# A change to a kernel

A Trainium2 kernel in raw Bass. Each change is traced through the code before it is run; then its result is given, and at the end why.

## The inputs

From the reference program:

~~~python
D_MODEL = 1024
BATCH = 1
SEQ = 2048
DEPTH = 1
DEC_BATCH = 8
DEC_SEQ = 1
PAST_LEN = 16384
PAGE_SIZE = 128
MIX_DIM = D_MODEL
CONV_DIM = MIX_DIM // 2
CONV_W = 3
MLSTM_DIM = MIX_DIM - CONV_DIM
MLSTM_HEADS = 4
MLSTM_DQK = MLSTM_DIM // MLSTM_HEADS
MLSTM_DV = MLSTM_DIM // MLSTM_HEADS
MLSTM_CHUNK = 64
N_MEM = 256
X_HEADS = 4
X_HEAD_DIM = D_MODEL // X_HEADS
D_FF = -(-8 * D_MODEL // (3 * 256)) * 256
IN_DIM = 3 * CONV_DIM + 4 * MLSTM_DIM + 2 * MLSTM_HEADS
EPS = 1e-6
kernel_name = 'hymba_conv_mlstm_memxattn_step'
_drawn_inputs = setup_inputs
def setup_inputs(seed: int = 0) -> dict:
    key = jax.random.key(seed)
    ks = jax.random.split(key, 32)
    nrm = jax.random.normal
    f = jnp.float32
    b_in = 0.02 * nrm(ks[10], (DEPTH, IN_DIM), f)
    b_in = b_in.at[:, -MLSTM_HEADS:].add(jnp.linspace(3.0, 6.0, MLSTM_HEADS, dtype=f))
    return {
        'x_prompt': nrm(ks[0], (BATCH, SEQ, D_MODEL), f),
        'x_sample': nrm(ks[1], (DEC_BATCH, DEC_SEQ, D_MODEL), f),
        'mem_prompt': nrm(ks[2], (BATCH, N_MEM, D_MODEL), f),
        'state_conv': nrm(ks[3], (DEPTH, DEC_BATCH, CONV_W - 1, CONV_DIM), f),
        'state_mlstm_C': 0.3 * nrm(ks[4], (DEPTH, DEC_BATCH, MLSTM_HEADS, MLSTM_DV, MLSTM_DQK), f),
        'state_mlstm_n': 0.3 * nrm(ks[5], (DEPTH, DEC_BATCH, MLSTM_HEADS, MLSTM_DQK), f),
        'state_mlstm_m': nrm(ks[6], (DEPTH, DEC_BATCH, MLSTM_HEADS), f),
        'cache_mem_k': nrm(ks[7], (DEPTH, DEC_BATCH, N_MEM, X_HEADS, X_HEAD_DIM), f),
        'cache_mem_v': nrm(ks[8], (DEPTH, DEC_BATCH, N_MEM, X_HEADS, X_HEAD_DIM), f),
        'g_mix': 1.0 + 0.02 * nrm(ks[9], (DEPTH, D_MODEL), f),
        'w_in': nrm(ks[11], (DEPTH, D_MODEL, IN_DIM), f) * D_MODEL ** -0.5,
        'b_in': b_in,
        'conv_w': nrm(ks[12], (DEPTH, CONV_W, CONV_DIM), f) * CONV_W ** -0.5,
        'g_mh': 1.0 + 0.02 * nrm(ks[13], (DEPTH, MLSTM_DIM), f),
        'w_out': nrm(ks[14], (DEPTH, MIX_DIM, D_MODEL), f) * MIX_DIM ** -0.5,
        'g_cross': 1.0 + 0.02 * nrm(ks[15], (DEPTH, D_MODEL), f),
        'g_mem': 1.0 + 0.02 * nrm(ks[16], (DEPTH, D_MODEL), f),
        'w_xq': nrm(ks[17], (DEPTH, D_MODEL, X_HEADS * X_HEAD_DIM), f) * D_MODEL ** -0.5,
        'w_xkv': nrm(ks[18], (DEPTH, D_MODEL, 2 * X_HEADS * X_HEAD_DIM), f) * D_MODEL ** -0.5,
        'w_xo': nrm(ks[19], (DEPTH, X_HEADS * X_HEAD_DIM, D_MODEL), f) * (X_HEADS * X_HEAD_DIM) ** -0.5,
        'g_ffn': 1.0 + 0.02 * nrm(ks[20], (DEPTH, D_MODEL), f),
        'w_gu': nrm(ks[21], (DEPTH, D_MODEL, 2 * D_FF), f) * D_MODEL ** -0.5,
        'w_down': nrm(ks[22], (DEPTH, D_FF, D_MODEL), f) * D_FF ** -0.5,
        'g_final': 1.0 + 0.02 * nrm(ks[23], (D_MODEL,), f),
    }
def setup_inputs(seed=0):
    import zlib
    import numpy as np
    out = dict(_drawn_inputs(seed))
    spreads = {}
    factors = {'g_mh': 8.0, 'g_cross': 8.0, 'g_mem': 2.854, 'g_ffn': 4.813, 'g_final': 2.893}
    for name, (base, spread) in spreads.items():
        noise = np.random.default_rng([zlib.crc32(name.encode()), seed]).standard_normal(out[name].shape)
        drawn = base * np.exp(spread * noise) if base else spread * noise
        out[name] = __import__('jax').numpy.asarray(drawn.astype(out[name].dtype))
    for name, factor in factors.items():
        out[name] = (out[name] * factor).astype(out[name].dtype)
    return out
~~~

## The kernel

This version passes the check below. Parts that the changes do not touch are left out, as marked.

~~~python
from contextlib import ExitStack
import numpy as np
import concourse.bass as bass
from concourse import mybir
F32 = mybir.dt.float32
F32R = mybir.dt.float32r
ALU = mybir.AluOpType
ACT = mybir.ActivationFunctionType
AX = mybir.AxisListType
P = 128
D = 1024
KT = D // P
SEQ = 2048
NDEC = 8
BLOCKS = 4
TOK = SEQ // BLOCKS
DEC = NDEC // BLOCKS
W = TOK + DEC
GROUPS = [(0, 258), (258, W - 258)]
HEADS = 4
NMEM = 256
MT = NMEM // P
CHUNK = 128
CH = TOK // CHUNK
FF = 2816
FFG = [8, 7, 7]
EPS = 1e-6
KSCALE = P ** -0.5
XSCALE = 256 ** -0.5
MASKED = -1e30
G_KV = 16
O_GATE = 0
O_HEAD = 2
PER_HEAD = 7
O_OUT = O_HEAD + HEADS * PER_HEAD
O_XQ = O_OUT + KT
O_XO = O_XQ + KT
O_FF = []
_o = O_XO + KT
for _n in FFG:
    O_FF.append(_o)
    _o += 2 * _n + KT
G_BLK = _o
G_ALL = G_KV + BLOCKS * G_BLK
C_BIN = 0
C_NBO = 28
C_BK = 32
C_GI, C_GF = 36, 37
C_CW = 38
C_GMH = 50
C_GMIX, C_GCROSS, C_GMEM, C_GFFN, C_GFIN = 54, 62, 70, 78, 86
C_EPS = 94
NCST = 96
STEPS = {"v_gate": 14, "v_head": 28, "v_att": 12}
class Steps:
    def __init__(self, eng, sem, base, name, per):
        self.eng, self.sem, self.base, self.n, self.name, self.per = eng, sem, base, 0, name, per
    def __call__(self, ins):
        ins.then_inc(self.sem, 1)
        self.n += 1
    def settle(self):
        self.eng.wait_ge(self.sem, self.base + self.n)
    def end(self):
        if self.per != self.n:
            raise ValueError(f"{self.name}: {self.n} steps, declared {self.per}")
class Gemm:
    def __init__(self, half, k=0):
        self.half, self.k = half + k // 2, k % 2
    def at(self, k):
        return Gemm(self.half, self.k + k)
    @property
    def slot(self):
        return self.k
    @property
    def twice(self):
        return self.half * 4 + 2 * self.k
def trunk(nc, x_blk, mem_x, w_kv, w_st, cst_d, mats_d, st_conv, st_c, st_n, st_m, kc_d, vc_d,
          y, o_pconv, o_pc, o_pm, o_mk, o_mv, o_sconv, o_sc, o_sn, o_sm, rows_d):
    with ExitStack() as ctx:
        def sb(name, shape, dt=F32):
            return ctx.enter_context(nc.sbuf_tensor(name, shape, dt))
        def sem(name):
            return ctx.enter_context(nc.semaphore(name))
        def one(ap):
            return ap.rearrange("o p c -> (o p) c")
# ... lines 86 to 118 left out
        def cut(which, n, reset_to=None):
            if reset_to is not None:
                cursor[which] = reset_to
            a = cursor[which]
            cursor[which] = a + n
            t = big if which == "big" else work
            return t[:, a:a + n]
        qf, kf, vf, of = (cut("big", W) for _ in range(4))
# ... lines 127 to 144 left out
        hraw = cut("work", W)
        hsq = cut("work", W)
# ... lines 147 to 167 left out
        gb = ctx.enter_context(nc.psum_tensor("gb", [P, 4, 512], F32))
        ta = ctx.enter_context(nc.psum_tensor("ta", [P, 2, 512], F32))
        tb = ctx.enter_context(nc.psum_tensor("tb", [P, 512], F32))
        td = ctx.enter_context(nc.psum_tensor("td", [P, 512], F32))
        def sems(names):
            return [sem(n) for n in names.split()]
        cst_loaded, memx_loaded, xnext_loaded, x_loaded, set_up = sems(
# ... lines 175 to 179 left out
        ssq_done, ln_done, r_done = sems("ssq_done ln_done r_done")
        v_gate, v_head, v_att, v_dec, v_ffn = sems("v_gate v_head v_att v_dec v_ffn")
        a_gate, a_head = sems("a_gate a_head")
        gate_i, ls_done, rows_pre, rows_exp, rows_stored = sems("gate_i ls_done rows_pre rows_exp rows_stored")
        bc_loaded, bc_used, c_loaded, n_loaded, st_stored = sems("bc_loaded bc_used c_loaded n_loaded st_stored")
        bias_done, acol_t, acol_done, e_pre, e_done = sems("bias_done acol_t acol_done e_pre e_done")
        t_done, ktv_done, w_done, vs_done, qg_done = sems("t_done ktv_done w_done vs_done qg_done")
        n_done, nd_evac, state_done = sems("n_done nd_evac state_done")
        td_done, dk_done, dvs_done, dupd_done, dstate_done, dn_done, dnd_evac = sems(
            "td_done dk_done dvs_done dupd_done dstate_done dn_done dnd_evac")
        h_done, hsq_done, hn_done, hr_done, sig_pre = sems("h_done hsq_done hn_done hr_done sig_pre")
        conv_bias, yc_done, yh_done, y_hi, y_lo = sems("conv_bias yc_done yh_done y_hi y_lo")
        cache_loaded, kvh_done, s_done, mx_done, exp_done, p_done, pt_done, pt_evac = sems(
            "cache_loaded kvh_done s_done mx_done exp_done p_done pt_done pt_evac")
        pv_done, o_hi, o_lo, qd_done, do_hi, do_lo = sems("pv_done o_hi o_lo qd_done do_hi do_lo")
        ds_done, ds_evac, dst_done, dmx_done, dexp_done, dp_done, dpt_done, dpt_evac, dpv_done = sems(
            "ds_done ds_evac dst_done dmx_done dexp_done dp_done dpt_done dpt_evac dpv_done")
        dp_seen = sem("dp_seen")
        e_ffn, h_ffn, hid_hi, hid_lo = sems("e_ffn h_ffn hid_hi hid_lo")
        y_ready, y_stored, out_stored, vt_done, vt_evac, kv_stored = sems(
            "y_ready y_stored out_stored vt_done vt_evac kv_stored")
        m_stored, mdec_loaded, cvin_loaded, cv_stored = sems("m_stored mdec_loaded cvin_loaded cv_stored")
        def g_head(b, j, u):
            return Gemm(b * (G_BLK // 2) + j * PER_HEAD + (G_KV + O_HEAD) // 2, u * PER_HEAD)
        def g_blk(b, off, j=0):
            return Gemm(b * (G_BLK // 2) + j + (G_KV + off) // 2)
        def read_out(eng, g):
            eng.wait_ge(evacuated, g.twice + 6)
        def tile(t, e, n=1):
            return t[:, bass.ds(e, 1), :].rearrange("p o c -> p (o c)")
# ... lines 210 to 230 left out
        def _(pool):
            with pool.Fori(0, G_ALL // 2 + 1, 1) as j:
                for i in range(2):
                    pool.wait_ge(w_hi_done, j * 2 + i + 1)
                    pool.tensor_tensor(w_lo[:, i, :], w_raw[:, i, :], w_hi[:, i, :].bitcast(F32),
                                       ALU.subtract).then_inc(w_lo_done, 1)
        @block.tensor
        def _(pe):
# ... lines 239 to 249 left out
            def gemm(g, hi, lo, kts=KT, kwait=None, after=(None, None)):
                pe.wait_ge(w_lo_done, g.half * 2 + g.k + 1)
                for n, (col, wd) in enumerate(GROUPS):
                    group(g, n, col, wd, hi, lo, kts, kwait)
                    if after[n]:
                        after[n]()
            def sumsq(acc, banks, width=W):
                parts = GROUPS if width == W else [(0, width)]
                for bank, (col, wd) in zip(banks, parts):
                    mm = pe.matmul(bank[:, 0:wd], ones, acc[:, col:col + wd], start=True, stop=True)
                mm.then_inc(ssq_done, 1)
# ... lines 261 to 280 left out
            with pe.Fori(0, BLOCKS, 1) as b:
# ... lines 282 to 286 left out
                with pe.Fori(0, 2, 1) as j:
                    for u in range(2):
                        hd = b * 4 + j * 2 + u
                        def acols():
                            pe.wait_ge(rows_pre, b + 1)
                            pe.wait_ge(hr_done, hd + 1)
                            for c in range(CH):
                                t = pe.transpose(td[:, c * P:(c + 1) * P], a_row[:, c * P:(c + 1) * P], ident)
                            t.then_inc(acol_t, 1)
                        def t_part(c):
                            bank = ta[:, c % 2, :]
                            if c == 0:
                                pe.wait_ge(bias_done, hd * 3 + 3)
                            if c >= 2:
                                pe.wait_ge(ktv_done, hd * CH + (c - 1))
# ... lines 302 to 324 left out
                        def tdec():
                            pe.wait_ge(ktv_done, hd * CH + 3)
                            pe.wait_ge(w_done, hd * CH + 3)
                            for i in range(DEC):
                                pe.transpose(ta[0:1, 0, i * 256:i * 256 + P], kf[:, TOK + i:TOK + i + 1], ident)
                                t = pe.transpose(ta[0:1, 0, i * 256 + P:i * 256 + 2 * P],
                                                 vf[:, TOK + i:TOK + i + 1], ident)
                            t.then_inc(td_done, 1)
                        def dupd():
                            pe.wait_ge(dvs_done, hd + 1)
                            pe.wait_ge(acol_done, hd + 1)
                            for i in range(DEC):
                                mm = pe.matmul(td[:, i * 256:(i + 1) * 256], dk[0:1, i, 0:P], dvs[0:1, i, :],
                                               start=True, stop=True)
                            mm.then_inc(dupd_done, 1)
                        def dnum():
                            pe.wait_ge(dstate_done, hd + 1)
                            pe.wait_ge(state_done, hd * 5 + 5)
                            for i in range(DEC):
                                q1 = qf[:, TOK + i:TOK + i + 1]
                                pe.matmul(tb[:, i:i + 1], ds_dec[:, i, 0:P], q1, start=True, stop=True)
                                mm = pe.matmul(tb[:, DEC + i:DEC + i + 1], ds_dec[:, i, P:2 * P], q1,
                                               start=True, stop=True)
                            mm.then_inc(dn_done, 1)
                        def hnorm():
                            pe.wait_ge(hsq_done, hd * 2 + 2)
                            pe.wait_ge(dnd_evac, hd + 1)
                            pe.matmul(td[:, 0:GROUPS[0][1]], ones, hsq[:, 0:GROUPS[0][1]], start=True, stop=True)
                            pe.matmul(tb[:, 0:GROUPS[1][1]], ones, hsq[:, GROUPS[1][0]:W],
                                      start=True, stop=True).then_inc(hn_done, 1)
                        g = g_head(b, j, u)
                        for i in range(3):
# ... lines 357 to 383 left out
                    def ptrans(hd, ts):
                        for t in ts:
                            pe.wait_ge(p_done, hd * 4 + (t + 1))
                            if t >= 2:
                                pe.wait_ge(pt_evac, hd * 4 + (t - 1))
                            for mt in range(MT):
                                m = pe.transpose((tb, td)[t % 2][:, mt * P:(mt + 1) * P],
                                                 prob[:, t, mt * P:(mt + 1) * P], ident)
                            m.then_inc(pt_done, 1)
                    def pv(hd):
                        pe.wait_ge(pt_evac, hd * 4 + 4)
                        for dt, bank in enumerate((td[:, :], ta[:, 0, :])):
                            for mt in range(MT):
                                mm = pe.matmul(bank, vh[:, mt, dt * P:(dt + 1) * P], prob_t[:, mt, :],
                                               start=(mt == 0), stop=(mt == MT - 1))
                            mm.then_inc(pv_done, 1)
# ... lines 400 to 463 left out
        def _(act):
            act.preload_act_table_set("natural_log_exp_and_others")
            def w_high(g):
                s = g.slot
                act.wait_ge(w_loaded[s], g.half * 16 + 32)
                act.wait_ge(group_done, g.twice + 2)
                act.activation(w_hi[:, s, :], w_raw[:, s, :], ACT.Copy).then_inc(w_hi_done, 1)
            def col(c):
                return cst[:, c:c + 1]
            def dyn(c, e):
                return cst[:, bass.ds(e + c, 1)]
            def rnorm(r, banks, index, width=W):
                act.wait_ge(ssq_done, index + 1)
                parts = GROUPS if width == W else [(0, width)]
                for bank, (c, wd) in zip(banks, parts):
                    a = act.activation(lnt[:, c:c + wd], bank[:, 0:wd], ACT.Ln, scale=1.0 / D, bias=col(C_EPS))
                a.then_inc(ln_done, 1)
                act.wait_ge(ln_done, index + 1)
                act.activation(r[:, 0:width], lnt[:, 0:width], ACT.Exp, scale=-0.5).then_inc(r_done, 1)
            act.wait_ge(cst_loaded, 32)
            act.wait_ge(memx_loaded, 16)
            for k in range(KT):
                act.activation(xn_hi[:, k, 0:NMEM], memx[:, k, :], ACT.Copy, scale=col(C_GMEM + k)).then_inc(mix_hi, 1)
                act.wait_ge(mix_acc, k + 1)
                act.activation(sq_mix[:, 0:NMEM], memx[:, k, :], ACT.Square).then_inc(mix_sq, 1)
            for i in range(2):
                act.wait_ge(w_loaded[i], 16)
# ... lines 491 to 507 left out
            for k in range(KT):
                act.activation(xn_hi[:, k, :], x_next[:, k, :], ACT.Copy, scale=col(C_GMIX + k)).then_inc(mix_hi, 1)
                act.wait_ge(mix_acc, 9 + k + 1)
                act.activation(sq_mix[:], x_next[:, k, :], ACT.Square).then_inc(mix_sq, 1)
            act.wait_ge(kv_stored, 32)
            with act.Fori(0, BLOCKS, 1) as b:
# ... lines 514 to 519 left out
                read_out(act, g)
                act.activation(gi, gi, ACT.Identity, bias=col(C_GI)).then_inc(gate_i, 1)
                w_high(g.at(1))
                read_out(act, g.at(1))
# ... lines 524 to 529 left out
                st.settle()
                act.activation(gt1, gt1, ACT.Ln, bias=1.0).then_inc(ls_done, 1)
                st.end()
                act.wait_ge(rows_pre, b + 1)
                act.activation(rows[:, W:2 * W + DEC], rows[:, W:2 * W + DEC], ACT.Exp)
                act.activation(rows[:, 2 * W + DEC:], rows[:, 2 * W + DEC:], ACT.Exp, scale=-1.0).then_inc(rows_exp, 1)
                act.wait_ge(rows_exp, b + 1)
                act.dma_start(rows_d, rows[0:P:32, :]).then_inc(rows_stored, 16)
                act.dma_start(one(o_sm[bass.ds(b, 1)]), m_deco[:]).then_inc(m_stored, 16)
                act.wait_ge(y_stored, b * 16 + 16)
                act.dma_start(x[:], one(x_blk[bass.ds(b, 1)]).rearrange("p (k c) -> p k c", k=KT)).then_inc(x_loaded, 16)
                act.wait_ge(rows_stored, b * 16 + 16)
                with act.Fori(0, 2, 1) as j:
                    for u in range(2):
                        h = j * 2 + u
                        hd = b * 4 + j * 2 + u
                        g = g_head(b, j, u)
                        act.wait_ge(bc_used, hd + 1)
                        act.dma_start(bc, rows_d[bass.ds(h, 1), :].to_broadcast([P, 3 * W + DEC])).then_inc(bc_loaded, 16)
                        act.wait_ge(st_stored, hd * 32 + 32)
                        act.dma_start(ds_dec[:, :, 0:P], one(st_c[bass.ds(hd, 1)]).rearrange("p (s c) -> p s c", s=DEC)).then_inc(c_loaded, 16)
                        act.dma_start(n_dec, one(st_n[bass.ds(hd, 1)])).then_inc(n_loaded, 16)
                        w_high(g.at(0))
                        read_out(act, g.at(0))
                        act.activation(qf, qf, ACT.Identity, bias=dyn(C_BIN + u * 7, j * 14)).then_inc(bias_done, 1)
                        w_high(g.at(1))
                        read_out(act, g.at(1))
                        act.activation(kf, kf, ACT.Identity, scale=KSCALE, bias=dyn(C_BK + u, j * 2)).then_inc(bias_done, 1)
                        w_high(g.at(2))
                        read_out(act, g.at(2))
                        act.activation(vf, vf, ACT.Identity, bias=dyn(C_BIN + u * 7 + 2, j * 14)).then_inc(bias_done, 1)
                        act.wait_ge(acol_t, hd + 1)
                        act.activation(a_col.rearrange("p c h -> p (c h)"),
                                       td[:, :].rearrange("p (i r) -> p i r", r=32)[:, :, 0], ACT.Copy).then_inc(acol_done, 1)
                        act.wait_ge(acol_done, hd + 1)
                        act.wait_ge(e_pre, hd + 1)
                        for c in range(CH):
                            act.activation(emat[:, c * P:(c + 1) * P], emat[:, c * P:(c + 1) * P], ACT.Exp,
                                           bias=a_col[:, c, bass.ds(h, 1)]).then_inc(e_done, 1)
                        w_high(g.at(3))
                        def ktv_evac(c):
                            act.wait_ge(t_done, hd * CH + (c + 1))
                            if c >= 2:
                                act.wait_ge(n_done, hd * CH + (c - 1))
                            act.activation(ktv[:, c % 2, 0:2 * P], ta[:, c % 2, 0:2 * P], ACT.Copy).then_inc(ktv_done, 1)
                        def nd(c):
                            act.wait_ge(n_done, hd * CH + (c + 1))
                            act.activation(numden[:, :, c * P:(c + 1) * P],
                                           tb[:, 0:2 * P].rearrange("p (a c) -> p a c", a=2), ACT.Copy).then_inc(nd_evac, 1)
                        ktv_evac(0)
                        ktv_evac(1)
                        read_out(act, g.at(3))
                        act.activation(of, of, ACT.Exp, scale=-1.0, bias=dyn(C_NBO + u, j * 2)).then_inc(sig_pre, 1)
                        nd(0)
                        ktv_evac(2)
                        w_high(g.at(4))
                        read_out(act, g.at(4))
                        act.activation(cgb, cgb, ACT.Identity, bias=dyn(C_BIN + u * 7 + 4, j * 14)).then_inc(conv_bias, 1)
                        nd(1)
                        ktv_evac(3)
                        nd(2)
                        act.wait_ge(td_done, hd + 1)
                        act.activation(dk[0:1, :, 0:2 * P], ta[0:1, 0, :].rearrange("p (s c) -> p s c", s=DEC),
                                       ACT.Copy).then_inc(dk_done, 1)
                        w_high(g.at(5))
                        read_out(act, g.at(5))
                        act.activation(cgc, cgc, ACT.Identity, bias=dyn(C_BIN + u * 7 + 5, j * 14)).then_inc(conv_bias, 1)
                        nd(3)
                        act.wait_ge(h_done, hd * 3 + 1)
                        act.activation(hsq[:, 0:3 * P], hraw[:, 0:3 * P], ACT.Square).then_inc(hsq_done, 1)
                        act.wait_ge(dn_done, hd + 1)
                        act.activation(numden[:, :, TOK:W], tb[:, 0:2 * DEC].rearrange("p (a c) -> p a c", a=2),
                                       ACT.Copy).then_inc(dnd_evac, 1)
                        act.wait_ge(h_done, hd * 3 + 3)
                        act.activation(hsq[:, 3 * P:W], hraw[:, 3 * P:W], ACT.Square).then_inc(hsq_done, 1)
                        w_high(g.at(6))
                        read_out(act, g.at(6))
                        act.activation(chc, chc, ACT.Identity, bias=dyn(C_BIN + u * 7 + 6, j * 14)).then_inc(conv_bias, 1)
                        act.wait_ge(hn_done, hd + 1)
                        for bank, (c, wd) in zip((td, tb), GROUPS):
                            a = act.activation(hr[:, c:c + wd], bank[:, 0:wd], ACT.Ln, scale=1.0 / P, bias=col(C_EPS))
                        a.then_inc(a_head, 1)
                        act.wait_ge(a_head, hd + 1)
                        act.activation(hr, hr, ACT.Exp, scale=-0.5).then_inc(hr_done, 1)
                        act.wait_ge(yc_done, hd + 1)
                        act.activation(tile(act_hi, h), yc, ACT.Copy).then_inc(y_hi, 1)
                        act.wait_ge(yh_done, hd + 1)
                        act.activation(tile(act_hi, h + 4), hraw, ACT.Copy).then_inc(y_hi, 1)
                        act.dma_start(one(o_sc[bass.ds(hd, 1)]).rearrange("p (s c) -> p s c", s=DEC), ds_dec[:, :, 0:P]).then_inc(st_stored, 16)
                        act.dma_start(one(o_sn[bass.ds(hd, 1)]), n_dec).then_inc(st_stored, 16)
                act.wait_ge(y_lo, b * 8 + 8)
                act.dma_start(one(o_sconv[bass.ds(b, 1)]), cv_out[:].rearrange("p a b c -> p (a b c)")).then_inc(cv_stored, 16)
                act.dma_start(kc, one(kc_d[bass.ds(b, 1)]).rearrange("p (i m) -> p i m", m=NMEM)).then_inc(cache_loaded, 16)
                act.dma_start(vc, one(vc_d[bass.ds(b, 1)]).rearrange("p (i d) -> p i d", d=D)).then_inc(cache_loaded, 16)
                def res_tile(g, e, use, gain):
                    act.wait_ge(res_acc, b * 27 + e + (use * 9 + 1))
                    read_out(act, g)
                    if gain is not None:
                        act.activation(tile(xn_hi, e), tile(x, e), ACT.Copy, scale=dyn(gain, e)).then_inc(res_hi, 1)
                    act.activation(sq_res[:], tile(x, e), ACT.Square).then_inc(res_sq, 1)
                with act.Fori(0, KT // 2, 1) as j:
                    for i in range(2):
                        g = g_blk(b, O_OUT, j).at(i)
                        w_high(g)
                        res_tile(g, j * 2 + i, 0, C_GCROSS)
                rnorm(r_res, (ta[:, 0, :], ta[:, 1, :]), b * 4 + 2)
                act.wait_ge(st_stored, b * (32 * HEADS) + 32 * (HEADS + 1))
                with act.Fori(0, 2, 1) as j:
                    def kv_head(hd, h):
                        act.wait_ge(o_lo, hd * 2 + 1)
                        act.activation(kh, mem_kt[:, bass.ds(h * 2, 2), :], ACT.Copy)
                        act.activation(vh, mem_v[:, :, bass.ds(h * 256, 256)], ACT.Copy).then_inc(kvh_done, 1)
                    def soft(hd):
                        for t in range(4):
                            act.wait_ge(mx_done, hd * 2 + (t // 2 + 1))
                            act.activation(prob[:, t, :], ta[:, t // 2, (t % 2) * 256:(t % 2) * 256 + 256], ACT.Exp,
                                           scale=XSCALE, bias=mx[:, t, 1:2], accum_out=mx[:, t, 2:3]).then_inc(exp_done, 1)
                    def pt(hd):
                        for t in range(4):
                            act.wait_ge(pt_done, hd * 4 + (t + 1))
                            act.activation(prob_t[:, :, t * P:(t + 1) * P],
                                           (tb, td)[t % 2][:, 0:256].rearrange("p (m c) -> p m c", m=MT),
                                           ACT.Copy).then_inc(pt_evac, 1)
                    def out_high(hd, h):
                        for dt, bank in enumerate((td[:, :], ta[:, 0, :])):
                            act.wait_ge(pv_done, hd * 2 + (dt + 1))
                            act.activation(act_hi[:, bass.ds(h * 2 + dt, 1), 0:TOK].rearrange("p o c -> p (o c)"), bank,
                                           ACT.Copy).then_inc(o_hi, 1)
                    h0 = j * 2
                    hd0 = b * 4 + j * 2
                    g = g_blk(b, O_XQ, j * 2)
                    w_high(g.at(0))
                    w_high(g.at(1))
                    kv_head(hd0, h0)
                    soft(hd0)
                    w_high(g.at(2))
                    pt(hd0)
                    w_high(g.at(3))
                    out_high(hd0, h0)
                    kv_head(hd0 + 1, h0 + 1)
# ... lines 670 to 689 left out
                for gr, size in enumerate(FFG):
                    with act.Fori(0, size, 1) as f:
                        g = g_blk(b, O_FF[gr], f)
                        w_high(g)
                        read_out(act, g)
                        act.activation(et, gt, ACT.Exp, scale=-1.0).then_inc(e_ffn, 1)
                        w_high(g.at(1))
                        act.wait_ge(h_ffn, b * 22 + f + (fo + 1))
# ... lines 698 to 701 left out
                    with act.Fori(0, KT // 2, 1) as j:
                        for i in range(2):
                            g = g_blk(b, O_FF[gr] + 2 * size, j).at(i)
                            w_high(g)
                            if gr == len(FFG) - 1:
                                e = j * 2 + i
                                res_tile(g, e, 2, None)
                                act.wait_ge(mix_acc, b * 9 + e + 19)
                                act.activation(tile(xn_hi, e), tile(x_next, e), ACT.Copy, scale=dyn(C_GMIX, e)).then_inc(mix_hi, 1)
                                act.activation(sq_mix[:], tile(x_next, e), ACT.Square).then_inc(mix_sq, 1)
                rnorm(r_res, (ta[:, 0, :], ta[:, 1, :]), b * 4 + 4)
                act.wait_ge(y_ready, b * 8 + 8)
# ... lines 714 to 725 left out
        def _(v):
            def col(c):
                return cst[:, c:c + 1]
            def dyn(c, e):
                return cst[:, bass.ds(e + c, 1)]
            v.sem_inc(evacuated, 4)
            for s, n in ((hr_done, 1), (o_lo, 1), (bc_used, 1), (y_stored, 16), (m_stored, 16), (cv_stored, 16),
                         (st_stored, 32)):
                v.sem_inc(s, n)
            v.memset(acc_mix[:], 0.0).then_inc(mix_acc, 1)
            for t, val in ((d0[:], 0.0), (state[:], 0.0), (carry[:], 0.0), (m_st[:], 0.0)):
                v.memset(t, val).then_inc(set_up, 1)
            v.wait_ge(cst_loaded, 32)
            nbias = [(C_NBO + h, C_BIN + 7 * h + 3, -1.0) for h in range(HEADS)]
            nbias += [(C_BK + h, C_BIN + 7 * h + 1, KSCALE) for h in range(HEADS)]
            for dst, src, f in nbias:
                v.tensor_scalar(col(dst), col(src), f, None, ALU.mult).then_inc(set_up, 1)
            v.wait_ge(set_up, 4 + len(nbias))
            def prep(src, k, gain, hi, lo, hi_sem, hi_count, lo_sem):
                v.wait_ge(hi_sem, hi_count)
                v.scalar_tensor_tensor(out=lo, in0=src, scalar=gain, in1=hi, op0=ALU.mult,
                                       op1=ALU.subtract).then_inc(lo_sem, 1)
            def add_sq(acc, sq, sq_sem, count, acc_sem, acc_count, width=W):
                v.wait_ge(sq_sem, count)
                v.wait_ge(acc_sem, acc_count)
                v.tensor_tensor(acc[:, 0:width], acc[:, 0:width], sq[:, 0:width], ALU.add).then_inc(acc_sem, 1)
            v.wait_ge(memx_loaded, 16)
            for k in range(KT):
# ... lines 754 to 770 left out
            def evac_one(g, n, f):
                v.wait_ge(group_done, g.twice + (n + 1))
                c, wd = GROUPS[n]
                f(slice(c, c + wd), gb[:, 2 * g.slot + n, 0:wd]).then_inc(evacuated, 1)
            def evac(g, f):
                for n in range(2):
                    evac_one(g, n, f)
            def scaled(dst, r):
                return lambda c, ps: v.tensor_tensor(dst[:, c], ps, r[:, c], ALU.mult)
            with v.Fori(0, BLOCKS, 1) as b:
                st = Steps(v, v_gate, b * STEPS["v_gate"], "v_gate", STEPS["v_gate"])
# ... lines 782 to 809 left out
                v.tensor_tensor(rows[:, W:W + TOK].rearrange("p (c l) -> p c l", c=CH),
                                m_st[:, 0:CH].rearrange("p (c o) -> p c o", o=1).to_broadcast([P, CH, P]),
                                rows[:, 0:TOK].rearrange("p (c l) -> p c l", c=CH), ALU.subtract).then_inc(rows_pre, 1)
                v.wait_ge(rows_pre, b + 1)
                st(v.tensor_copy(m_st[:, 0:1], m_st[:, CH:CH + 1]))
                st.end()
                with v.Fori(0, 2, 1) as j:
                    for u in range(2):
# ... lines 818 to 821 left out
                        st = Steps(v, v_head, hd * per, "v_head", per)
# ... lines 823 to 826 left out
                        v.tensor_tensor(emat.rearrange("p (c l) -> p c l", c=CH),
                                        maskneg.rearrange("p (o l) -> p o l", o=1).to_broadcast([P, CH, P]),
                                        bc[:, 0:TOK].rearrange("p (c l) -> p c l", c=CH), ALU.subtract).then_inc(e_pre, 1)
                        evac(g.at(2), scaled(vf, r_mix))
                        v.wait_ge(bias_done, hd * 3 + 1)
                        v.tensor_tensor(qg[:, 0:TOK], qf[:, 0:TOK], bc[:, W:W + TOK], ALU.mult).then_inc(qg_done, 1)
                        evac(g.at(3), scaled(of, r_mix))
                        def wv(c):
                            s = c % 2
                            last = emat[:, c * P + P - 1:c * P + P]
                            v.wait_ge(ktv_done, hd * CH + (c + 1))
                            v.wait_ge(e_done, hd * CH + (c + 1))
                            v.tensor_tensor(w_sb[:, s, :], ta[:, s, 2 * P:3 * P], emat[:, c * P:(c + 1) * P],
                                            ALU.mult).then_inc(w_done, 1)
                            v.tensor_scalar(vs_sb[:, s, :], ktv[:, s, P:3 * P], last, None, ALU.mult).then_inc(vs_done, 1)
                        def update(c):
                            decay = bc[:, W + c * P + P - 1:W + c * P + P]
                            v.wait_ge(nd_evac, hd * CH + (c + 1))
                            v.wait_ge(state_done, hd * 5 + (c + 1))
                            v.scalar_tensor_tensor(out=ws, in0=ws, scalar=decay, in1=tb[:, 2 * P:4 * P],
                                                   op0=ALU.mult, op1=ALU.add).then_inc(state_done, 1)
                        def h_cols(c0, c1):
                            num, den = numden[:, 0, c0:c1], numden[:, 1, c0:c1]
                            st(v.scalar_tensor_tensor(out=den, in0=den, scalar=-1.0, in1=den, op0=ALU.mult, op1=ALU.max))
                            st.settle()
                            st(v.tensor_tensor(den, den, bc[:, 2 * W + DEC + c0:2 * W + DEC + c1], ALU.max))
                            st.settle()
                            st(v.reciprocal(den, den))
                            st.settle()
                            v.tensor_tensor(hraw[:, c0:c1], num, den, ALU.mult).then_inc(h_done, 1)
                        def sigmoid(c0, c1):
                            st(v.reciprocal(of[:, c0:c1], of[:, c0:c1]))
                        wv(0)
                        wv(1)
                        evac_one(g.at(4), 0, scaled(cgb, r_mix))
                        update(0)
                        v.wait_ge(sig_pre, hd + 1)
                        st(v.tensor_scalar(of, of, 1.0, None, ALU.add))
                        wv(2)
                        st.settle()
                        sigmoid(0, 2 * P)
                        evac_one(g.at(4), 1, scaled(cgb, r_mix))
                        update(1)
                        wv(3)
                        sigmoid(2 * P, W)
                        evac_one(g.at(5), 0, scaled(cgc, r_mix))
                        update(2)
                        v.wait_ge(dk_done, hd + 1)
                        for i in range(DEC):
                            a = v.tensor_scalar(dvs[0:1, i, :], dk[0:1, i, P:3 * P], bc[0:1, 2 * W + i:2 * W + i + 1],
                                                None, ALU.mult)
                        a.then_inc(dvs_done, 1)
                        h_cols(0, 3 * P)
                        evac_one(g.at(5), 1, scaled(cgc, r_mix))
                        update(3)
                        v.wait_ge(c_loaded, hd * 16 + 16)
                        v.wait_ge(n_loaded, hd * 16 + 16)
                        v.wait_ge(state_done, hd * 5 + 5)
                        for i in range(DEC):
# ... lines 886 to 889 left out
                        for i in range(DEC):
                            st(v.scalar_tensor_tensor(out=ds_dec[:, i, :], in0=ds_dec[:, i, :],
                                                      scalar=bc[:, W + TOK + i:W + TOK + i + 1],
                                                      in1=td[:, i * 256:(i + 1) * 256], op0=ALU.mult, op1=ALU.add))
                        st.settle()
                        v.tensor_copy(n_dec, ds_dec[:, :, P]).then_inc(dstate_done, 1)
                        v.wait_ge(nd_evac, hd * CH + 4)
                        h_cols(3 * P, TOK)
                        evac_one(g.at(6), 0, scaled(chc, r_mix))
                        v.wait_ge(dnd_evac, hd + 1)
                        h_cols(TOK, W)
                        v.wait_ge(h_done, hd * 3 + 3)
                        v.sem_inc(bc_used, 1)
                        evac_one(g.at(6), 1, scaled(chc, r_mix))
# ... lines 904 to 919 left out
                        st(v.scalar_tensor_tensor(out=yc[:, TOK:W], in0=cin[:, 1, :], scalar=tap[1],
                                                  in1=yc[:, TOK:W], op0=ALU.mult, op1=ALU.add))
                        st.settle()
                        st(v.scalar_tensor_tensor(out=yc, in0=ub[:, 2:W + 2], scalar=tap[2], in1=yc,
                                                  op0=ALU.mult, op1=ALU.add))
                        st.settle()
                        v.tensor_tensor(yc, yc, cgb, ALU.mult).then_inc(yc_done, 1)
                        v.wait_ge(y_hi, hd * 2 + 1)
                        v.tensor_tensor(tile(act_lo, h), yc, tile(act_hi, h).bitcast(F32), ALU.subtract).then_inc(y_lo, 1)
                        v.wait_ge(hr_done, hd + 2)
                        st(v.tensor_tensor(hraw, hraw, hr, ALU.mult))
                        st.settle()
                        v.scalar_tensor_tensor(out=hraw, in0=hraw, scalar=dyn(C_GMH + u, j * 2), in1=of,
                                               op0=ALU.mult, op1=ALU.mult).then_inc(yh_done, 1)
                        v.wait_ge(y_hi, hd * 2 + 2)
                        v.tensor_tensor(tile(act_lo, h + 4), hraw, tile(act_hi, h + 4).bitcast(F32),
                                        ALU.subtract).then_inc(y_lo, 1)
                        st.end()
                def add_x(e):
                    xt = tile(x, e)
                    return lambda c, ps: v.tensor_tensor(x_cols(e, c), x_cols(e, c), ps, ALU.add)
                def x_cols(e, c):
                    return x[:, bass.ds(e, 1), c].rearrange("p o c -> p (o c)")
                def res_tile(g, e, use, gain):
                    read_out(v, g)
                    if gain is not None:
                        prep(tile(x, e), None, dyn(gain, e), tile(xn_hi, e).bitcast(F32), tile(xn_lo, e),
                             res_hi, b * 16 + e + (use * 8 + 1), res_lo)
                    add_sq(acc_res, sq_res, res_sq, b * 24 + e + (use * 8 + 1), res_acc, b * 27 + e + (use * 9 + 1))
# ... lines 949 to 957 left out
                with v.Fori(0, 2, 1) as j:
                    per = STEPS["v_att"]
                    st = Steps(v, v_att, (b * 2 + j) * per, "v_att", per)
                    def soft(hd):
                        for i in range(2):
                            v.wait_ge(s_done, hd * 2 + (i + 1))
                            st(v.tensor_reduce(mx[:, 2 * i:2 * i + 2, 0], ta[:, i, :].rearrange("p (t m) -> p t m", t=2),
                                               AX.X, ALU.max))
                            st.settle()
                            v.tensor_scalar(mx[:, 2 * i:2 * i + 2, 1], mx[:, 2 * i:2 * i + 2, 0], -XSCALE, None,
                                            ALU.mult).then_inc(mx_done, 1)
                        for t in range(4):
                            v.wait_ge(exp_done, hd * 4 + (t + 1))
                            st(v.reciprocal(mx[:, t, 3:4], mx[:, t, 2:3]))
                            st.settle()
                            v.tensor_scalar(prob[:, t, :], prob[:, t, :], mx[:, t, 3:4], None, ALU.mult).then_inc(p_done, 1)
                    def out_low(hd, h):
                        for dt, bank in enumerate((td[:, :], ta[:, 0, :])):
                            v.wait_ge(o_hi, hd * 2 + (dt + 1))
                            o = [t[:, bass.ds(h * 2 + dt, 1), 0:TOK].rearrange("p o c -> p (o c)") for t in (act_lo, act_hi)]
                            v.tensor_tensor(o[0], bank, o[1].bitcast(F32), ALU.subtract).then_inc(o_lo, 1)
                    def q_dec(u, g, h):
                        read_out(v, g)
                        v.tensor_copy(qd[:, bass.ds(h * 2, 2), :], q_att[:, u, :, TOK:W]).then_inc(qd_done, 1)
# ... lines 982 to 1006 left out
                v.tensor_tensor(act_lo[:, :, TOK:W], td[:, 0:16].rearrange("p (k i) -> p k i", i=DEC),
                                act_hi[:, :, TOK:W].bitcast(F32), ALU.subtract).then_inc(do_lo, 1)
                with v.Fori(0, KT // 2, 1) as j:
                    for i in range(2):
# ... lines 1011 to 1016 left out
                for gr, size in enumerate(FFG):
                    with v.Fori(0, size, 1) as f:
# ... lines 1019 to 1033 left out
                        v.wait_ge(hid_hi, fi + 1)
                        v.tensor_tensor(tile(act_lo, f), ht, tile(act_hi, f).bitcast(F32), ALU.subtract).then_inc(hid_lo, 1)
                        st.end()
                    fo += size
# ... lines 1038 to 1051 left out
def kernel(x_prompt, x_sample, mem_prompt, state_conv, state_mlstm_C, state_mlstm_n, state_mlstm_m,
# ... lines 1053 to 1057 left out
    A = np.ascontiguousarray
    def feat(a):
        return A(np.asarray(a).T.reshape(KT, P, -1).transpose(1, 0, 2))
    def chunk(w, c0, n=P):
        k = w.shape[0] // P
        out = np.zeros((P, KT, P), f)
        out[:, :k, :n] = w[:, c0:c0 + n].reshape(k, P, n).transpose(1, 0, 2)
        return out.reshape(P, KT * P)
# ... lines 1066 to 1073 left out
    GO = 7 * C2
# ... lines 1075 to 1083 left out
    st = list(gate_w)
# ... lines 1085 to 1135 left out
    aps = {n: nc.dram_tensor(n, a.shape, F32, kind="ExternalInput").ap() for n, a in ins.items()}
    aps.update({n: nc.dram_tensor(n, s, F32, kind="ExternalOutput").ap() for n, s in outs.items()})
    aps["rows_d"] = nc.dram_tensor("rows_d", (HEADS, 3 * W + DEC), F32, kind="Internal").ap()
    trunk(nc, **aps)
    res = run_bass_kernel_spmd(nc, [ins], core_ids=[0]).results[0]
    def tokens(a, n):
        return a.transpose(2, 1, 0).reshape(n, D)
# ... lines 1143 to 1157 left out
~~~

## The check

Each version is built for the chip and then run in the instruction-level simulator with its race detector on. The run must end, and the outputs must be finite and agree with the reference within bounds. A version can fail by a data race, a semaphore race, a deadlock, NaN or inf, wrong values, a read of memory that it has not written, or a refusal by the build. The simulator fills memory that was never written with NaN and refuses most reads of bytes that still belong to an earlier tile.

## Change 1, to the kernel above

~~~diff
--- before.py
+++ after.py
@@ -43,7 +43,6 @@
 G_BLK = _o
 G_ALL = G_KV + BLOCKS * G_BLK
 C_BIN = 0
-C_NBO = 28
 C_BK = 32
 C_GI, C_GF = 36, 37
 C_CW = 38
@@ -51,7 +50,7 @@
 C_GMIX, C_GCROSS, C_GMEM, C_GFFN, C_GFIN = 54, 62, 70, 78, 86
 C_EPS = 94
 NCST = 96
-STEPS = {"v_gate": 14, "v_head": 28, "v_att": 12}
+STEPS = {"v_gate": 14, "v_head": 26, "v_att": 12}
 class Steps:
     def __init__(self, eng, sem, base, name, per):
         self.eng, self.sem, self.base, self.n, self.name, self.per = eng, sem, base, 0, name, per
@@ -187,7 +186,7 @@
         n_done, nd_evac, state_done = sems("n_done nd_evac state_done")
         td_done, dk_done, dvs_done, dupd_done, dstate_done, dn_done, dnd_evac = sems(
             "td_done dk_done dvs_done dupd_done dstate_done dn_done dnd_evac")
-        h_done, hsq_done, hn_done, hr_done, sig_pre = sems("h_done hsq_done hn_done hr_done sig_pre")
+        h_done, hsq_done, hn_done, hr_done, a_sig, sig_pre, sig_done = sems("h_done hsq_done hn_done hr_done a_sig sig_pre sig_done")
         conv_bias, yc_done, yh_done, y_hi, y_lo = sems("conv_bias yc_done yh_done y_hi y_lo")
         cache_loaded, kvh_done, s_done, mx_done, exp_done, p_done, pt_done, pt_evac = sems(
             "cache_loaded kvh_done s_done mx_done exp_done p_done pt_done pt_evac")
@@ -538,6 +537,7 @@
                 act.dma_start(one(o_sm[bass.ds(b, 1)]), m_deco[:]).then_inc(m_stored, 16)
                 act.wait_ge(y_stored, b * 16 + 16)
                 act.dma_start(x[:], one(x_blk[bass.ds(b, 1)]).rearrange("p (k c) -> p k c", k=KT)).then_inc(x_loaded, 16)
+                w_high(g_blk(b, O_HEAD))
                 act.wait_ge(rows_stored, b * 16 + 16)
                 with act.Fori(0, 2, 1) as j:
                     for u in range(2):
@@ -546,13 +546,12 @@
                         g = g_head(b, j, u)
                         act.wait_ge(bc_used, hd + 1)
                         act.dma_start(bc, rows_d[bass.ds(h, 1), :].to_broadcast([P, 3 * W + DEC])).then_inc(bc_loaded, 16)
+                        w_high(g.at(1))
+                        read_out(act, g.at(0))
+                        act.activation(qf, qf, ACT.Identity, bias=dyn(C_BIN + u * 7, j * 14)).then_inc(bias_done, 1)
                         act.wait_ge(st_stored, hd * 32 + 32)
                         act.dma_start(ds_dec[:, :, 0:P], one(st_c[bass.ds(hd, 1)]).rearrange("p (s c) -> p s c", s=DEC)).then_inc(c_loaded, 16)
                         act.dma_start(n_dec, one(st_n[bass.ds(hd, 1)])).then_inc(n_loaded, 16)
-                        w_high(g.at(0))
-                        read_out(act, g.at(0))
-                        act.activation(qf, qf, ACT.Identity, bias=dyn(C_BIN + u * 7, j * 14)).then_inc(bias_done, 1)
-                        w_high(g.at(1))
                         read_out(act, g.at(1))
                         act.activation(kf, kf, ACT.Identity, scale=KSCALE, bias=dyn(C_BK + u, j * 2)).then_inc(bias_done, 1)
                         w_high(g.at(2))
@@ -566,7 +565,6 @@
                         for c in range(CH):
                             act.activation(emat[:, c * P:(c + 1) * P], emat[:, c * P:(c + 1) * P], ACT.Exp,
                                            bias=a_col[:, c, bass.ds(h, 1)]).then_inc(e_done, 1)
-                        w_high(g.at(3))
                         def ktv_evac(c):
                             act.wait_ge(t_done, hd * CH + (c + 1))
                             if c >= 2:
@@ -576,32 +574,41 @@
                             act.wait_ge(n_done, hd * CH + (c + 1))
                             act.activation(numden[:, :, c * P:(c + 1) * P],
                                            tb[:, 0:2 * P].rearrange("p (a c) -> p a c", a=2), ACT.Copy).then_inc(nd_evac, 1)
+                        def lsg(i, *args, **kw):
+                            if i:
+                                act.wait_ge(a_sig, hd * 3 + i)
+                            act.activation(hsq, *args, **kw).then_inc(a_sig, 1)
                         ktv_evac(0)
+                        w_high(g.at(3))
                         ktv_evac(1)
                         read_out(act, g.at(3))
-                        act.activation(of, of, ACT.Exp, scale=-1.0, bias=dyn(C_NBO + u, j * 2)).then_inc(sig_pre, 1)
+                        lsg(0, of, ACT.Abs, bias=dyn(C_BIN + u * 7 + 3, j * 14))
                         nd(0)
+                        lsg(1, hsq, ACT.Exp, scale=-1.0)
                         ktv_evac(2)
                         w_high(g.at(4))
+                        nd(1)
+                        ktv_evac(3)
+                        lsg(2, hsq, ACT.Ln, bias=1.0)
                         read_out(act, g.at(4))
                         act.activation(cgb, cgb, ACT.Identity, bias=dyn(C_BIN + u * 7 + 4, j * 14)).then_inc(conv_bias, 1)
-                        nd(1)
-                        ktv_evac(3)
                         nd(2)
                         act.wait_ge(td_done, hd + 1)
                         act.activation(dk[0:1, :, 0:2 * P], ta[0:1, 0, :].rearrange("p (s c) -> p s c", s=DEC),
                                        ACT.Copy).then_inc(dk_done, 1)
+                        act.wait_ge(sig_pre, hd + 1)
+                        act.activation(of, of, ACT.Exp).then_inc(sig_done, 1)
                         w_high(g.at(5))
+                        nd(3)
+                        act.wait_ge(h_done, hd * 3 + 1)
+                        act.activation(hsq[:, 0:2 * P], hraw[:, 0:2 * P], ACT.Square).then_inc(hsq_done, 1)
                         read_out(act, g.at(5))
                         act.activation(cgc, cgc, ACT.Identity, bias=dyn(C_BIN + u * 7 + 5, j * 14)).then_inc(conv_bias, 1)
-                        nd(3)
-                        act.wait_ge(h_done, hd * 3 + 1)
-                        act.activation(hsq[:, 0:3 * P], hraw[:, 0:3 * P], ACT.Square).then_inc(hsq_done, 1)
                         act.wait_ge(dn_done, hd + 1)
                         act.activation(numden[:, :, TOK:W], tb[:, 0:2 * DEC].rearrange("p (a c) -> p a c", a=2),
                                        ACT.Copy).then_inc(dnd_evac, 1)
                         act.wait_ge(h_done, hd * 3 + 3)
-                        act.activation(hsq[:, 3 * P:W], hraw[:, 3 * P:W], ACT.Square).then_inc(hsq_done, 1)
+                        act.activation(hsq[:, 2 * P:W], hraw[:, 2 * P:W], ACT.Square).then_inc(hsq_done, 1)
                         w_high(g.at(6))
                         read_out(act, g.at(6))
                         act.activation(chc, chc, ACT.Identity, bias=dyn(C_BIN + u * 7 + 6, j * 14)).then_inc(conv_bias, 1)
@@ -615,6 +622,7 @@
                         act.activation(tile(act_hi, h), yc, ACT.Copy).then_inc(y_hi, 1)
                         act.wait_ge(yh_done, hd + 1)
                         act.activation(tile(act_hi, h + 4), hraw, ACT.Copy).then_inc(y_hi, 1)
+                        w_high(g.at(7))
                         act.dma_start(one(o_sc[bass.ds(hd, 1)]).rearrange("p (s c) -> p s c", s=DEC), ds_dec[:, :, 0:P]).then_inc(st_stored, 16)
                         act.dma_start(one(o_sn[bass.ds(hd, 1)]), n_dec).then_inc(st_stored, 16)
                 act.wait_ge(y_lo, b * 8 + 8)
@@ -630,8 +638,8 @@
                 with act.Fori(0, KT // 2, 1) as j:
                     for i in range(2):
                         g = g_blk(b, O_OUT, j).at(i)
-                        w_high(g)
                         res_tile(g, j * 2 + i, 0, C_GCROSS)
+                        w_high(g.at(1))
                 rnorm(r_res, (ta[:, 0, :], ta[:, 1, :]), b * 4 + 2)
                 act.wait_ge(st_stored, b * (32 * HEADS) + 32 * (HEADS + 1))
                 with act.Fori(0, 2, 1) as j:
@@ -658,7 +666,6 @@
                     h0 = j * 2
                     hd0 = b * 4 + j * 2
                     g = g_blk(b, O_XQ, j * 2)
-                    w_high(g.at(0))
                     w_high(g.at(1))
                     kv_head(hd0, h0)
                     soft(hd0)
@@ -736,8 +743,7 @@
             for t, val in ((d0[:], 0.0), (state[:], 0.0), (carry[:], 0.0), (m_st[:], 0.0)):
                 v.memset(t, val).then_inc(set_up, 1)
             v.wait_ge(cst_loaded, 32)
-            nbias = [(C_NBO + h, C_BIN + 7 * h + 3, -1.0) for h in range(HEADS)]
-            nbias += [(C_BK + h, C_BIN + 7 * h + 1, KSCALE) for h in range(HEADS)]
+            nbias = [(C_BK + h, C_BIN + 7 * h + 1, KSCALE) for h in range(HEADS)]
             for dst, src, f in nbias:
                 v.tensor_scalar(col(dst), col(src), f, None, ALU.mult).then_inc(set_up, 1)
             v.wait_ge(set_up, 4 + len(nbias))
@@ -854,21 +860,17 @@
                             st(v.reciprocal(den, den))
                             st.settle()
                             v.tensor_tensor(hraw[:, c0:c1], num, den, ALU.mult).then_inc(h_done, 1)
-                        def sigmoid(c0, c1):
-                            st(v.reciprocal(of[:, c0:c1], of[:, c0:c1]))
                         wv(0)
                         wv(1)
                         evac_one(g.at(4), 0, scaled(cgb, r_mix))
                         update(0)
-                        v.wait_ge(sig_pre, hd + 1)
-                        st(v.tensor_scalar(of, of, 1.0, None, ALU.add))
                         wv(2)
-                        st.settle()
-                        sigmoid(0, 2 * P)
                         evac_one(g.at(4), 1, scaled(cgb, r_mix))
                         update(1)
                         wv(3)
-                        sigmoid(2 * P, W)
+                        h_cols(0, 2 * P)
+                        v.wait_ge(a_sig, hd * 3 + 1)
+                        st(v.tensor_scalar(of, of, dyn(C_BIN + u * 7 + 3, j * 14), 0.0, ALU.add, ALU.min))
                         evac_one(g.at(5), 0, scaled(cgc, r_mix))
                         update(2)
                         v.wait_ge(dk_done, hd + 1)
@@ -876,7 +878,9 @@
                             a = v.tensor_scalar(dvs[0:1, i, :], dk[0:1, i, P:3 * P], bc[0:1, 2 * W + i:2 * W + i + 1],
                                                 None, ALU.mult)
                         a.then_inc(dvs_done, 1)
-                        h_cols(0, 3 * P)
+                        v.wait_ge(a_sig, hd * 3 + 3)
+                        st.settle()
+                        v.tensor_tensor(of, of, hsq, ALU.subtract).then_inc(sig_pre, 1)
                         evac_one(g.at(5), 1, scaled(cgc, r_mix))
                         update(3)
                         v.wait_ge(c_loaded, hd * 16 + 16)
@@ -894,7 +898,7 @@
                         st.settle()
                         v.tensor_copy(n_dec, ds_dec[:, :, P]).then_inc(dstate_done, 1)
                         v.wait_ge(nd_evac, hd * CH + 4)
-                        h_cols(3 * P, TOK)
+                        h_cols(2 * P, TOK)
                         evac_one(g.at(6), 0, scaled(chc, r_mix))
                         v.wait_ge(dnd_evac, hd + 1)
                         h_cols(TOK, W)
@@ -926,6 +930,7 @@
                         v.tensor_tensor(yc, yc, cgb, ALU.mult).then_inc(yc_done, 1)
                         v.wait_ge(y_hi, hd * 2 + 1)
                         v.tensor_tensor(tile(act_lo, h), yc, tile(act_hi, h).bitcast(F32), ALU.subtract).then_inc(y_lo, 1)
+                        v.wait_ge(sig_done, hd + 1)
                         v.wait_ge(hr_done, hd + 2)
                         st(v.tensor_tensor(hraw, hraw, hr, ALU.mult))
                         st.settle()
~~~

### Trace

1. Hunks in order.
 - Constants: C_NBO is removed, and STEPS v_head goes 28 to 26.
 - Semaphores a_sig and sig_done are added.
 - ACT: one `w_high(g_blk(b, O_HEAD))` before the head loop.
 - Head start: `w_high(g.at(0))` is removed, `w_high(g.at(1))` and the qf bias move up, and the ds_dec/n_dec loads move down.
 - `w_high(g.at(3))` moves behind ktv_evac(0). lsg writes hsq three times (Abs, Exp, Ln), `of` gets an Exp after sig_pre, and the Square split moves to 2*P.
 - `w_high(g.at(7))` at head end.
 - Out-projection loop: `w_high(g)` becomes `w_high(g.at(1))` after res_tile.
 - Attention loop: `w_high(g.at(0))` is removed.
 - DVE: nbias is shortened; sigmoid is removed; min/add on `of`, a subtract of hsq, new h_cols ranges, and a sig_done wait.

2. Constants. The removed C_NBO columns 28..31 have no printed reader left: `dyn(C_NBO + u, ...)` is gone. set_up counts use `4 + len(nbias)`, now 8, so the wait follows the list.
 v_head: three st calls go (the add and two reciprocals) and one comes (the tensor_scalar), so 28 - 2 = 26. h_cols is still called three times with three st each. `st.end()` holds.

3. Does the new sigmoid compute the same value? Abs gives |x+b| into hsq, then exp(-|.|), then Ln with bias 1. DVE makes min(x+b, 0) and subtracts hsq, which is log sigmoid; ACT's Exp gives sigmoid, and the last product uses `of`. The old code reached the same value as 1/(1+exp(-x-b)). The functions Abs, Exp and Ln: the Trainium skill's ScalarE page lists abs as filler in every set and names exp and ln together in `natural_log_exp_and_others`, the set preloaded.

4. Is hsq ordered? The previous head's readers are the hnorm matmuls, and ACT waited `hn_done, hd + 1` before going on. Within the head, `act.wait_ge(a_sig, hd * 3 + i)` separates the three passes. DVE waits `a_sig, hd * 3 + 3` before subtracting, and ACT waits `sig_pre, hd + 1` before the Squares overwrite hsq. For hd=0 the values are 1, 2, 3; for hd=15 they are 46, 47, 48. `of` is rewritten by DVE only after a_sig hd*3+1, when Abs has read it, and `st.settle()` covers the read-after-write. The aliasing of the work slices is in lines left out. On the printed lines this place is in order.

5. h_cols(0, 2*P) needs numden chunks 0 and 1: update(1) in front waits `nd_evac, hd * CH + 2`. h_cols(2*P, TOK) follows `nd_evac, hd * CH + 4`. h_done is still three per head, and hsq_done still two. The final read of `of` follows the sig_done wait. Closed.

6. What does w_high(g) prepare? It waits `group_done, g.twice + 2`, and evac_one waits `g.twice + (n + 1)` for gemm g's own groups. So w_high(g) runs after gemm g ends. It waits `w_loaded[s], g.half * 16 + 32`, the slot's load after g's own, so it converts the weights of gemm g+2 in the same slot. Every g must appear exactly once, since Pool consumes one w_hi_done per gemm: `pool.wait_ge(w_hi_done, j * 2 + i + 1)`, for G_ALL + 2 conversions.

7. Count per block, before, over the changed regions: heads 4 x 7 = 28 (at(0)..at(6)), out loop 8, attention at(0) for j=0 and j=1 = 2; total 38.
 After: 1 before the heads, 4 x 7 = 28 (at(1)..at(7)), out loop 8, attention at(0) none; total 37. One is missing per block.

8. Which one? Indices relative to the block: O_OUT = 2 + 28 = 30, O_XQ = 38, O_XO = 46. The pre-loop call does index 2. Head 0 does 3..9, and 9 is head 1's first. The last head ends with 30 = O_OUT. The out loop's g.at(1) does 31..38, and its last, j=3 and i=1, gives 38 = O_XQ. Attention j=0 has `g = g_blk(b, O_XQ, j * 2)`, base 38, and calls at(1), at(2), at(3): 39, 40, 41. Attention j=1 has base 42 and calls 43, 44, 45. Index 42 is called nowhere.
 Could lines 670 to 689 hold it? They are unchanged, and the passing version already called 42 by the printed `w_high(g.at(0))` at j=1; the eight projections 38..45 were covered by the four printed calls twice. A further call there would have been one too many before. The hole is real.

9. What follows in block 0, j=1? The conversion of gemm 44 (slot 0) never happens. ACT goes on to w_high(43): it waits w_loaded[1] for gemm 45's weights and group_done for gemm 43, writes w_hi[:, 1] and increments w_hi_done. That increment is the count Pool awaits for gemm 44, slot 0. Pool then runs `pool.tensor_tensor(w_lo[:, 0], w_raw[:, 0], w_hi[:, 0]...)`.
 Who orders the DMA that loaded gemm 44 into w_raw[:, 0] before this read? Pool itself waits for no w_loaded; the path was ACT's wait on w_loaded[0] in the missing w_high(42). The wait that stands in is on w_loaded[1], another DMA's semaphore. The Trainium skill's DMA page says completion is not FIFO per issuing engine, and only the full semaphore count shows that a DMA's data landed. So nothing on the printed lines shows the DMA write of w_raw[:, 0] and Pool's read to be ordered. The loader lines are left out; a chained wait there on slot 0's semaphore would order them.

10. Values: w_hi[:, 0] at that moment still holds gemm 42's high part, so gemm 44 gets a stale high part and a remainder that is not small. Query projection numbers would suffer too.

11. Does it also hang? After block 0, w_hi_done is one short, so Pool's gemm n is released by the conversion of n+1, which needs only gemm n-1: progress is possible there, subject to hidden PE order. In block 1 the second hole makes it two short: gemm n then needs conversion n+2, which waits `group_done` of gemm n itself. ACT, Pool and PE wait on one another for ever.

12. Remaining places: the moved ds_dec loads still follow `st_stored, hd * 32 + 32` and precede DVE's c_loaded wait. `w_high(g_blk(b, O_HEAD))` converts for index 4 after gemm 2, the same as the removed first call. For the deliberate reorders in the head, t_part and group are partly left out, so PE's order there is not settled.

13. Ranking: the Pool read of w_raw[:, 0], likely unordered, is met in block 0's attention, j=1; stale weights come with it; the circular wait comes in block 1 at the latest. A race detector meets the unordered access first, so a data race is forecast, with deadlock as the nearest alternative if the loader orders its slots.

Verdict before the run: it fails with a data race (chance of passing: 3 in 100).

### Result

The version deadlocked.

~~~text
DeadlockException: Deadlock detected!
simulate(): machine quiescent with 7 timeline(s) still parked — deadlock:
  Core 0: ACT waits for SP, SP waits for PL, PL waits for ACT.
  The program has branches, so an instruction said to be still to come may never run.
  Core 0: ACT is stuck at I-6766 (FusedRegOps, just before kernel.py:469): w_loaded_odd (Sem106) is 1456 and must be >= 1472. SP I-115 (DMACopy, kernel.py:225) adds 16 on each pass of its loop, and SP is stuck in that loop at I-6619; 1 more instruction would add to it.
  Core 0: SP is stuck at I-6619 (FusedRegOps, just before kernel.py:225): w_lo_done (Sem108) is 181 and must be >= 182. PL I-136 (TensorTensor, kernel.py:234) adds 1 on each pass of its loop, and PL is stuck in that loop at I-140; 1 more instruction would add to it.
  Core 0: PL is stuck at I-140 (TensorTensor, kernel.py:234): w_hi_done (Sem107) is 181 and must be >= 182. ACT I-3377 (Activation, kernel.py:469) adds 1 on each pass of its loop, and ACT is stuck in that loop at I-6766; 35 more instructions would add to it.
  Core 0: DVE is stuck at I-5776 (TensorTensor, kernel.py:785): group_done (Sem109) is 362 and must be >= 363. PE I-419 (Matmult, kernel.py:245) adds 1 on each pass of its loop, and PE is stuck in that loop at I-1863; 71 more instructions would add to it.
  Core 0: PE is stuck at I-1863 (RegisterAlu, just before kernel.py:245): w_lo_done (Sem108) is 181 and must be >= 182. PL I-136 (TensorTensor, kernel.py:234) adds 1 on each pass of its loop, and PL is stuck in that loop at I-140; 1 more instruction would add to it.
~~~

## Trying a fix

Step 8 names the missing `w_high`, relative index 42. ACT's 1472 is its wait in `w_high(181)`, for gemm 183; 181 conversions instead of 183 show gemms 58 and 180 skipped. SP, PL and ACT close the ring. The repair must yield 38 to 45 once each.

~~~diff
--- before.py
+++ after.py
@@ -636,9 +636,13 @@
                         act.activation(tile(xn_hi, e), tile(x, e), ACT.Copy, scale=dyn(gain, e)).then_inc(res_hi, 1)
                     act.activation(sq_res[:], tile(x, e), ACT.Square).then_inc(res_sq, 1)
-                with act.Fori(0, KT // 2, 1) as j:
+                with act.Fori(0, KT // 2 - 1, 1) as j:
                     for i in range(2):
                         g = g_blk(b, O_OUT, j).at(i)
                         res_tile(g, j * 2 + i, 0, C_GCROSS)
                         w_high(g.at(1))
+                g = g_blk(b, O_OUT, KT // 2 - 1)
+                res_tile(g, KT - 2, 0, C_GCROSS)
+                w_high(g.at(1))
+                res_tile(g.at(1), KT - 1, 0, C_GCROSS)
                 rnorm(r_res, (ta[:, 0, :], ta[:, 1, :]), b * 4 + 2)
                 act.wait_ge(st_stored, b * (32 * HEADS) + 32 * (HEADS + 1))
@@ -667,4 +671,5 @@
                     hd0 = b * 4 + j * 2
                     g = g_blk(b, O_XQ, j * 2)
+                    w_high(g.at(0))
                     w_high(g.at(1))
                     kv_head(hd0, h0)
~~~

The output projection now calls `w_high` for 31 to 37, and the two attention passes call it for 38 to 45, so each block again has no hole and no repeat. Conversion 38 returns to its place after `rnorm`, as in the passing version. The peeled last pair passes plain integers to `bass.ds`, a small build risk. The changed head code already ran through block 0, but its values were never compared, so a hidden second fault remains possible. Chance of passing: 87 in 100.

The patched version passed the check.

The run confirms that the two hunks together restore the passing check; neither was tested alone, and the patched version was not run on a chip. The patch cures the fault. It gives up the early `w_high(38)`, which is again behind `rnorm` and the `st_stored` wait. In the cause, "gemms 58 and 180 skipped" names the skipped calls; the unconverted gemms are 60 and 182.

## Why change 1 failed

The rule comes from the code: one conversion per gemm, in order, since Pool only counts. Before the change, `w_high(g.at(0))` in each attention pass supplied offsets 38 and 42. Stopping the out loop at 37 keeps `w_high(38)` from being called twice. A chip would hang as well, because no increment can ever satisfy these waits (not run).

The trace in hindsight. Steps 7 and 8 found the missing call, and step 11 the circular wait. Step 13 went wrong: "A race detector meets the unordered access first". Step 9 itself had left the loader's ordering open, yet it was ranked above a cycle that the printed lines make certain. The run went through block 0's hole with no race reported; the printed lines do not say whether anything ordered that load. The patched version has neither the hole nor the stale weights of step 10.

Step 11 rightly foresaw a circular wait in block 1; it named only the `group_done` wait, not the load wait that ACT meets first. `w_high` waits `w_loaded[s]` before `group_done`, so ACT stopped there. The `group_done` wait, 364 against 362, would have blocked too: `gemm` waits `w_lo_done` 182 for gemm 181. Working 16 + 122 + 42 = 180 through `w_high`, Pool's wait and `gemm` would have shown a deadlock whatever the loader does.

To carry over. When a change shifts calls that each feed one count of a shared in-order pipeline, list the indices called over every loop and block. If any is missing, carry the shortfall forward until a consumer's count needs a producer that waits on that same consumer.
